# A change to a kernel

A Trainium2 kernel in Tile for eight cores. Each change is traced through the code before it is run; then its result is given, and at the end why.

## The inputs

From the reference program:

~~~python
D_MODEL = 1024
BATCH = 1
SEQ = 1024
DEPTH = 1
D_MIX = D_MODEL
D_CONV = D_MIX // 2
CONV_GROUPS = 8
D_GLA = D_MIX - D_CONV
GLA_HEADS = 4
HEAD_V = D_GLA // GLA_HEADS
HEAD_K = HEAD_V // 2
D_GLA_K = GLA_HEADS * HEAD_K
GATE_RANK = 16
GATE_NORMALIZER = 16.0
CHUNK = 64
D_FF = 2816
CONV_WIDTH = 3
EPS = 1e-6
SPLIT_SIZES = (D_CONV, D_CONV, D_CONV,
               D_GLA_K, D_GLA_K, D_GLA, D_GLA,
               GATE_RANK, GATE_RANK)
D_IN = sum(SPLIT_SIZES)
kernel_name = "hybrid_shortconv_gla_convffn_encoder"
_drawn_inputs = setup_float32
def setup_float32(seed: int = 0) -> dict:
    key = jax.random.key(0)
    ks = jax.random.split(key, 20)
    f32 = jnp.float32
    nrm = lambda k, shape, scale: jax.random.normal(k, shape, f32) * scale
    gain = lambda k, shape: 1.0 + 0.05 * jax.random.normal(k, shape, f32)
    return {
        "x": jax.random.normal(ks[0], (BATCH, SEQ, D_MODEL), f32),
        "norm_mix_pre": gain(ks[1], (DEPTH, D_MODEL)),
        "norm_mix_post": gain(ks[2], (DEPTH, D_MODEL)),
        "norm_ffn_pre": gain(ks[3], (DEPTH, D_MODEL)),
        "norm_ffn_post": gain(ks[4], (DEPTH, D_MODEL)),
        "w_in": nrm(ks[5], (DEPTH, D_MODEL, D_IN), D_MODEL ** -0.5),
        "conv_a": nrm(ks[6], (DEPTH, CONV_WIDTH, D_CONV), CONV_WIDTH ** -0.5),
        "gate_up_fwd": nrm(ks[7], (DEPTH, GATE_RANK, D_GLA_K), GATE_RANK ** -0.5),
        "gate_bias_fwd": nrm(ks[8], (DEPTH, D_GLA_K), 0.1),
        "gate_up_bwd": nrm(ks[9], (DEPTH, GATE_RANK, D_GLA_K), GATE_RANK ** -0.5),
        "gate_bias_bwd": nrm(ks[10], (DEPTH, D_GLA_K), 0.1),
        "gla_head_norm": gain(ks[11], (DEPTH, HEAD_V)),
        "w_out": nrm(ks[12], (DEPTH, D_MIX, D_MODEL), D_MIX ** -0.5),
        "w_up": nrm(ks[13], (DEPTH, D_MODEL, 2 * D_FF), D_MODEL ** -0.5),
        "conv_ffn": nrm(ks[14], (DEPTH, CONV_WIDTH, 2 * D_FF), CONV_WIDTH ** -0.5),
        "w_down": nrm(ks[15], (DEPTH, D_FF, D_MODEL), D_FF ** -0.5),
    }
def setup_float32(seed=0):
    import zlib
    import numpy as np
    out = dict(_drawn_inputs(seed))
    spreads = {}
    factors = {'gate_bias_fwd': 4.621, 'gate_bias_bwd': 4.306}
    for name, (base, spread) in spreads.items():
        noise = np.random.default_rng([zlib.crc32(name.encode()), seed]).standard_normal(out[name].shape)
        drawn = base * np.exp(spread * noise) if base else spread * noise
        out[name] = jnp.asarray(drawn.astype(out[name].dtype))
    for name, factor in factors.items():
        out[name] = (out[name] * factor).astype(out[name].dtype)
    return out
def setup_inputs():
    return {k: jnp.asarray(v).astype(jnp.bfloat16) for k, v in setup_float32(0).items()}
~~~

## The kernel

This version passes the check below.

~~~python
import math
import concourse.bass as bass
from concourse import mybir
from concourse.libnrt import (
    TRN2_NUM_CORES_PER_NODE,
    PhysicalAddress,
    get_dma_mask_from_physical,
    logical_to_physical_core_id,
)
from concourse.kernels.custom_comms.operand import DstId, remote_transfer
BF = mybir.dt.bfloat16
F32 = mybir.dt.float32
ACT = mybir.ActivationFunctionType
OP = mybir.AluOpType
ET = mybir.EngineType
P = 128
T = 1024
D = 1024
KT = 8
DFF = 2816
HF = DFF // 2
NF = HF // P
EPS = 1e-6
OWN = 130
OWX = 132
def input_shard_spec():
    return {
        "gate_up_fwd": (None, None, ("core_a", "core_b")),
        "gate_up_bwd": (None, None, ("core_a", "core_b")),
        "gate_bias_fwd": (None, ("core_a", "core_b")),
        "gate_bias_bwd": (None, ("core_a", "core_b")),
    }
class Peers:
    def __init__(self, arm):
        self.r = arm.logical % 8
        self.base = arm.logical - self.r
        self.par = arm.node_id_4 & 1
        self.me = arm.pa.phys
    def phys(self, r):
        return logical_to_physical_core_id(self.base + r, self.par, trn_type="TRN2")
    def mask(self, r):
        return get_dma_mask_from_physical(self.me, self.phys(r))
    def mask_from(self, a, b):
        return get_dma_mask_from_physical(self.phys(a), self.phys(b))
    def send(self, r, mask, sem, src, dst):
        pa = PhysicalAddress.from_phys(self.phys(r))
        return remote_transfer(
            dst_ids=[DstId(rid=pa.rid, pnc=pa.pnc)],
            dma_engine_mask=mask,
            remote_sem=sem.sem,
            src=src,
            dst=dst,
        )
    def spread(self, n=2):
        taken, masks = 0, {}
        order = sorted(range(8), key=lambda d: bin(self.mask(d)).count("1"))
        for d in order:
            free = self.mask(d) & ~taken
            mine = [e for e in range(16) if free >> e & 1][:n]
            assert len(mine) == n
            masks[d] = sum(1 << e for e in mine)
            taken |= masks[d]
        return masks
def kernel(tc, ins, outs):
    nc = tc.nc
    x = ins["x"][0]
    w_in = ins["w_in"][0]
    w_out = ins["w_out"][0]
    w_up = ins["w_up"][0]
    w_down = ins["w_down"][0]
    out = outs[0][0]
    groups = [list(range(8))]
    pid = nc.partition_id()
    head = pid // 2
    u = pid % 2
    import contextlib
    with contextlib.ExitStack() as st:
        st.enter_context(nc.allow_low_precision("bf16 operands"))
        st.enter_context(nc.allow_non_contiguous_dma("weight column slices"))
        const = st.enter_context(tc.sbuf_pool(name="const", bufs=1))
        wts = st.enter_context(tc.sbuf_pool(name="wts", bufs=1))
        act = st.enter_context(tc.sbuf_pool(name="act", bufs=1))
        work = st.enter_context(tc.sbuf_pool(name="work", bufs=2))
        psum = st.enter_context(tc.psum_pool(name="ps", bufs=8))
        def ps(shape, dt=F32):
            return psum.tile(shape, dt, tag="ps", name="ps")
        mst = contextlib.ExitStack()
        mix = mst.enter_context(tc.sbuf_pool(name="mix", bufs=1))
        def after(inst, other):
            tc.add_manual_dep(
                inst.ins, other.ins.name,
                mybir.DependencyInfo(mybir.DependencyClass.Sync, mybir.DependencyReason.DATA),
                reason="bounded prefetch",
            )
        xts = [mix.tile([P, D], BF, tag="xt", bufs=8, name="xt") for _ in range(8)]
        xw = act.tile([P, D], BF, name="xw")
        prowA = const.tile([10, P], BF, name="prowA")
        wr = mix.tile([P, KT, 224], BF, tag="wr", name="wr")
        w_in_k = w_in.rearrange("(k p) c -> p k c", p=P)
        for i in range(8):
            nc.sync.dma_start(out=xts[i][:], in_=x[i * P:(i + 1) * P, :])
            if i == 0:
                nc.sync.dma_start(out=prowA[0:8, :], in_=ins["norm_mix_pre"][0].rearrange("(k p) -> k p", p=P))
            if i == 1:
                nc.sync.dma_start(out=wr[:, :, 0:64], in_=w_in_k[:, :, bass.ds(pid * 64 + 2048, 64)])
                nc.sync.dma_start(out=wr[:, :, 64:96], in_=w_in_k[:, :, 3072:3104])
        nc.sync.dma_start(out=wr[:, :, 160:224], in_=w_in_k[:, :, bass.ds(head * 64 + 1792, 64)])
        nc.sync.dma_start(out=wr[:, :, 96:160], in_=w_in_k[:, :, bass.ds(head * 64 + 1536, 64)])
        nc.sync.dma_start(out=xw[:], in_=x[bass.ds(pid * P, P), :])
        nc.scalar.preload_act_table_set("natural_log_exp_and_others")
        warm = mix.tile([P, D], BF, tag="junk", bufs=1, name="junk")
        nc.vector.memset(warm[:], 0.0)
        wps = ps([P, 512])
        for _ in range(4):
            nc.tensor.matmul(wps[:], warm[:, 0:P], warm[:, 0:512], start=True, stop=True)
        ident = const.tile([P, P], BF, name="ident")
        nc.gpsimd.memset(ident[:], 1.0)
        nc.gpsimd.affine_select(
            out=ident[:], in_=ident[:], pattern=[[1, P]], compare_op=OP.is_equal,
            fill=0.0, base=0, channel_multiplier=-1,
        )
        prow = const.tile([102, P], BF, name="prow")
        gup = const.tile([32, P], BF, name="gup")
        nc.gpsimd.memset(gup[:], 0.0)
        gp = nc.gpsimd
        gp.dma_start(out=prowA[8:9, 0:64], in_=ins["gate_bias_fwd"][0:1, :])
        gp.dma_start(out=prowA[8:9, 64:128], in_=ins["gate_bias_bwd"][0:1, :])
        gp.dma_start(out=gup[0:16, 0:64], in_=ins["gate_up_fwd"][0])
        gp.dma_start(out=gup[16:32, 64:128], in_=ins["gate_up_bwd"][0])
        gp.dma_start(out=prowA[9:10, :], in_=ins["gla_head_norm"][0:1, :])
        w2 = wts.tile([P, KT, 2048], BF, tag="wbig", name="w2")
        cf = ins["conv_ffn"][0]
        rows = [
            (66, 78, ins["conv_a"][0].rearrange("t (k p) -> (t k) p", p=P)),
            (78, 86, ins["norm_mix_post"][0].rearrange("(k p) -> k p", p=P)),
            (86, 94, ins["norm_ffn_pre"][0].rearrange("(k p) -> k p", p=P)),
            (94, 102, ins["norm_ffn_post"][0].rearrange("(k p) -> k p", p=P)),
        ]
        for t in range(3):
            rows.append((11 * t, 11 + 11 * t, cf[t, bass.ds(u * HF, HF)].rearrange("(k p) -> k p", p=P)))
            rows.append((33 + 11 * t, 44 + 11 * t, cf[t, bass.ds(u * HF + DFF, HF)].rearrange("(k p) -> k p", p=P)))
        for c0, s0 in ((1536, 2560), (1792, 2816), (0, 512), (512, 1024), (1024, 0), (256, 768), (768, 1280), (1280, 256)):
            nc.sync.dma_start(out=w2[:, :, c0:c0 + 256], in_=w_in_k[:, :, s0:s0 + 256])
            for a, b, src in rows[:2]:
                nc.sync.dma_start(out=prow[a:b, :], in_=src)
            rows = rows[2:]
        dgp = const.tile([P, KT, P], BF, name="dgp")
        wo = wts.tile([P, KT, D], BF, tag="wmid", name="wo")
        wo_v = w_out.rearrange("(k p) c -> p k c", p=P)
        pieces = []
        for k2 in range(8):
            pieces.append(nc.sync.dma_start(out=wo[:, k2:k2 + 1, :], in_=wo_v[:, k2:k2 + 1, :]))
        wug = wts.tile([P, KT, HF], BF, name="wug")
        wuv = wts.tile([P, KT, HF], BF, name="wuv")
        w_up_k = w_up.rearrange("(k p) c -> p k c", p=P)
        def bounded(inst, n=3):
            after(inst, pieces[-n])
            pieces.append(inst)
        held = []
        for c0 in range(0, HF, 256):
            n = min(256, HF - c0)
            for wt, o0 in ((wug, 0), (wuv, DFF)):
                d_ = nc.sync.dma_start(out=wt[:, :, c0:c0 + n], in_=w_up_k[:, :, bass.ds(u * HF + (o0 + c0), n)])
                bounded(d_)
                if len(pieces) == 9:
                    held.append(d_)
        ones_d = const.tile([P, P], BF, name="ones_d")
        nc.vector.memset(ones_d[:], 1.0 / D)
        ones_e = const.tile([P, P], BF, name="ones_e")
        nc.vector.memset(ones_e[:], 1.0 / P)
        sgn = const.tile([P, 2], F32, name="sgn")
        nc.vector.memset(sgn[0:64, 0:1], 1.0 / 16)
        nc.vector.memset(sgn[64:128, 0:1], -1.0 / 16)
        nc.vector.memset(sgn[0:64, 1:2], -1.0 / 16)
        nc.vector.memset(sgn[64:128, 1:2], 1.0 / 16)
        epsc = const.tile([P, 1], F32, name="epsc")
        nc.vector.memset(epsc[:], EPS)
        mhalf = const.tile([P, 2], F32, name="mhalf")
        nc.vector.memset(mhalf[:], -0.5)
        lnq = const.tile([P, 1], F32, name="lnq")
        nc.vector.memset(lnq[:], math.log(0.125))
        g_pre_t = const.tile([P, 8], F32, name="g_pre_t")
        g_pre = g_pre_t[:]
        pB = const.tile([P, 2], F32, name="pB")
        bias = pB[:, 0:1]
        hnorm = pB[:, 1:2]
        def gpre():
            ptp = ps([P, 8], BF)
            nc.tensor.transpose(ptp[:], prowA[0:8, :], ident[0:8, 0:8])
            nc.vector.tensor_copy(g_pre_t[:], ptp[:])
        def biases():
            ptb = ps([P, 10], BF)
            nc.tensor.transpose(ptb[:], prowA[:], ident[0:10, 0:10])
            nc.vector.tensor_copy(pB[:], ptb[:, 8:10])
        def rsqrt(dst, src, eps, tmp=None):
            t_ = dst if tmp is None else tmp
            nc.scalar.activation(t_, src, ACT.Ln, bias=epsc[:] if eps else 0.0)
            nc.scalar.activation(dst, t_, ACT.Exp, scale=-0.5)
        o_got = act.tile([P, 4, OWN], BF, name="o_got")
        h2 = act.tile([P, KT, OWN], BF, name="h2")
        g_got = act.tile([P, NF, P], BF, name="g_got")
        cst = st.enter_context(contextlib.ExitStack())
        cc = cst.enter_context(
            tc.collective(replica_groups=groups, shared_outs=[o_got[:], h2[:], g_got[:]], sems=3)
        )
        s_o, s_h, s_g = cc.sems
        def arms():
            return tc.SwitchCoreId([ET.Pool], n=TRN2_NUM_CORES_PER_NODE)
        wa = wts.tile([P, KT, 224], BF, name="wa")
        def wv():
            nc.vector.tensor_tensor(
                wa[:, :, 0:96], wr[:, :, 0:96], g_pre.unsqueeze(2).broadcast_to([P, KT, 96]), OP.mult)
        def wqk():
            nc.gpsimd.tensor_tensor(
                wa[:, :, 96:224], wr[:, :, 96:224], g_pre.unsqueeze(2).broadcast_to([P, KT, 128]), OP.mult)
        dup = const.tile([P, 2, 2, 64], BF, name="dup")
        for a in range(2):
            nc.gpsimd.tensor_copy(dup[:, a, :, :], ident[:, 64 * a:64 * a + 64].unsqueeze(1).broadcast_to([P, 2, 64]))
        xT = act.tile([P, KT, T + 4], BF, tag="xT", name="xT")
        nc.vector.memset(xT[:, :, 0:2], 0.0)
        nc.vector.memset(xT[:, :, T + 2:T + 4], 0.0)
        ms = const.tile([P, 9], F32, name="ms")
        rs = const.tile([P, 9], F32, name="rs")
        rs2 = const.tile([P, 8], F32, name="rs2")
        vtok = mix.tile([P, 8, 64], BF, name="vtok")
        lrT = mix.tile([32, T + 1], BF, name="lrT")
        nc.vector.memset(lrT[:, 0:1], 0.0)
        X = mix.tile([P, T], F32, name="X")
        Xc = X[:].rearrange("p (c t) -> p c t", t=P)
        q_in = mix.tile([P, T], BF, name="q_in")
        k_in = mix.tile([P, T], BF, name="k_in")
        ktok = mix.tile([P, 8, P], BF, name="ktok")
        lnx = const.tile([P, 9], F32, name="lnx")
        qk = [None] * 4
        lrps = [None] * 2
        vls = [None] * 8
        grs = [None] * 8
        lrts = [None] * 8
        def stats(i, eng=nc.scalar):
            src = xts[i] if i < 8 else xw
            vec = eng is nc.vector
            junk = mix.tile([P, D], BF, tag="junkv" if vec and i < 8 else "junk", bufs=1, name="junk")
            if vec:
                nc.vector.scalar_tensor_tensor(junk[:], src[:], 1.0 / D, src[:], OP.mult, OP.mult, accum_out=ms[:, i:i + 1])
            else:
                nc.scalar.activation(junk[:], src[:], ACT.Square, scale=1.0 / 32, accum_out=ms[:, i:i + 1])
        def roots(i, n=1):
            rsqrt(rs[:, i:i + n], ms[:, i:i + n], EPS, tmp=lnx[:, i:i + n])
        def rootp(i):
            nc.gpsimd.tensor_scalar(lnx[:, i:i + 2], ms[:, i:i + 2], EPS, 0.0, OP.add, OP.add)
            nc.gpsimd.tensor_tensor(rs[:, i:i + 2], lnx[:, i:i + 2], mhalf[:], OP.pow)
        def root2(i):
            nc.gpsimd.tensor_tensor(rs2[:, i:i + 2], rs[:, i:i + 2], rs[:, i:i + 2], OP.mult)
        def transp(i):
            xt = xts[i]
            tp = ps([P, KT, P], BF)
            for k in range(KT):
                nc.tensor.transpose(tp[:, k, :], xt[:, k * P:(k + 1) * P], ident[:])
            nc.vector.tensor_copy(xT[:, :, 2 + i * P:2 + (i + 1) * P], tp[:])
        def vlm(i):
            if i % 2 == 0:
                vt_ = ps([P, 192 + P])
                vls[i] = vls[i + 1] = vt_[:, 0:192].rearrange("p (a c) -> p a c", a=2)
                grs[i] = grs[i + 1] = vt_[:, 192:192 + P]
            vl = vls[i][:, i % 2, :]
            for k in range(KT):
                nc.tensor.matmul(vl, xT[:, k, 2 + i * P:2 + (i + 1) * P], wa[:, k, 0:96], start=k == 0, stop=k == KT - 1)
        def gram(i):
            for k in range(KT):
                xc = xT[:, k, 2 + i * P:2 + (i + 1) * P]
                nc.tensor.matmul(grs[i], xc, xc, start=k == 0, stop=k == KT - 1)
        def gdiag(i):
            gd = mix.tile([P, P], BF, tag="gd", bufs=2, name="gd")
            nc.vector.scalar_tensor_tensor(gd[:], grs[i], 1.0 / D, ident[:], OP.mult, OP.mult, accum_out=ms[:, i:i + 1])
        def lrt_(i):
            lrt = mix.tile([P, 32], BF, tag="lrt", bufs=3, name="lrt")
            nc.scalar.activation(lrt[:], vls[i][:, i % 2, 64:96], ACT.Copy, scale=rs[:, i:i + 1])
            lrts[i] = lrt
        def vt(i):
            nc.vector.tensor_tensor(
                vtok[:, i:i + 2, :], vls[i][:, :, 0:64], rs2[:, i:i + 2].unsqueeze(2).broadcast_to([P, 2, 64]), OP.mult)
        def lrm(i):
            hf = i // 4
            if i % 4 == 0:
                lrps[hf] = ps([32, 512], BF)
            nc.tensor.transpose(lrps[hf][:, (i % 4) * P:(i % 4 + 1) * P], lrts[i][:], ident[:])
            if i % 4 == 3:
                nc.scalar.copy(lrT[:, 1 + hf * 512:1 + (hf + 1) * 512], lrps[hf][:])
        kqp, kqs = [None] * 2, [None] * 2
        def kqm(hf, k0, k1):
            if k0 == 0:
                kqp[hf] = ps([P, 512])
            for k in range(k0, k1):
                nc.tensor.matmul(
                    kqp[hf][:], wa[:, k, 96:224],
                    xT[:, k, 2 + hf * 512:2 + (hf + 1) * 512], start=k == 0, stop=k == KT - 1)
        def kqc(hf):
            kqs[hf] = mix.tile([P, 512], BF, tag="kqs", bufs=2, name="kqs")
            nc.scalar.copy(kqs[hf][:], kqp[hf][:])
        def kqd(hf):
            for a in (1, 0):
                qk[2 * hf + a] = ps([P, 512])
                nc.tensor.matmul(qk[2 * hf + a][:], dup[:, a, :, :].rearrange("p d f -> p (d f)"), kqs[hf][:], start=True, stop=True)
        pres = [None] * 2
        eqk = [None] * 2
        def prem(hf):
            pre = ps([P, 512])
            nc.tensor.matmul(pre[0:64, :], gup[:, 0:64], lrT[:, 1 + hf * 512:513 + hf * 512], start=True, stop=True)
            nc.tensor.matmul(pre[64:128, :], gup[:, 64:128], lrT[:, hf * 512:512 + hf * 512], start=True, stop=True)
            pres[hf] = pre
        abs_, mns = [None] * 2, [None] * 2
        def gate_abs(hf):
            ab = mix.tile([P, 512], F32, tag="ab", bufs=2, name="ab")
            nc.scalar.activation(ab[:], pres[hf][:], ACT.Abs, bias=bias)
            abs_[hf] = ab
        def gate_ex(hf):
            nc.scalar.activation(abs_[hf][:], abs_[hf][:], ACT.Exp, scale=-1.0)
        def gate_ln(hf):
            nc.scalar.activation(abs_[hf][:], abs_[hf][:], ACT.Ln, bias=1.0)
        def gate_min(hf):
            mn = mix.tile([P, 512], F32, tag="mn", bufs=2, name="mn")
            nc.vector.tensor_scalar(mn[:], pres[hf][:], bias, 0.0, OP.add, OP.min)
            mns[hf] = mn
        def gate_scan(hf):
            sl = slice(hf * 512, (hf + 1) * 512)
            mn = mns[hf]
            nc.vector.tensor_tensor_scan(
                X[:, sl], mn[:], abs_[hf][:], 0.0 if hf == 0 else X[:, 511:512], OP.add, OP.subtract)
        def gate_dd(hf):
            dd = mns[hf][:].rearrange("p (c t) -> p c t", t=P)
            nc.vector.tensor_tensor(
                dd, Xc[:, 4 * hf:4 * hf + 4, :],
                Xc[:, 4 * hf:4 * hf + 4, 64:65].broadcast_to([P, 4, P]), OP.subtract,
            )
        eks, eqs = [None] * 2, [None] * 2
        def gate_ek(hf):
            eks[hf] = mix.tile([P, 512], BF, tag="ee", bufs=4, name="ek")
            nc.scalar.activation(eks[hf][:], mns[hf][:], ACT.Exp, scale=sgn[:, 1:2])
        def gate_eq(hf):
            eqs[hf] = mix.tile([P, 512], BF, tag="ee", bufs=4, name="eq")
            nc.scalar.activation(eqs[hf][:], mns[hf][:], ACT.Exp, scale=sgn[:, 0:1], bias=lnq[:])
        def kscaled(hf):
            sl = slice(hf * 512, (hf + 1) * 512)
            nc.vector.tensor_tensor(k_in[:, sl], qk[2 * hf + 1][:], eks[hf][:], OP.mult)
        def qscaled(hf):
            sl = slice(hf * 512, (hf + 1) * 512)
            nc.vector.tensor_tensor(q_in[:, sl], qk[2 * hf][:], eqs[hf][:], OP.mult)
        def ktm(hf):
            kt = ps([P, 4, P], BF)
            for c in range(4):
                nc.tensor.transpose(kt[:, c, :], k_in[:, (4 * hf + c) * P:(4 * hf + c + 1) * P], ident[:])
            nc.scalar.copy(ktok[:, 4 * hf:4 * hf + 4, :], kt[:])
        am = mix.tile([P, 2, 8, P], BF, tag="wr", name="am")
        scs = {}
        def scm(hf, d):
            sc = ps([P, 4, P])
            for c in range(4):
                cs = slice((4 * hf + c) * P, (4 * hf + c + 1) * P)
                nc.tensor.matmul(sc[:, c, :], k_in[64 * d:64 * d + 64, cs], q_in[64 * d:64 * d + 64, cs], start=True, stop=True)
            scs[hf, d] = sc
        def amc(hf, d):
            dst = am[:, d, 4 * hf:4 * hf + 4, :]
            if d == 0 or hf == 0:
                nc.scalar.copy(dst, scs[hf, d][:])
            else:
                nc.vector.tensor_copy(dst, scs[hf, d][:])
            sg = 1 if d == 0 else -1
            nc.gpsimd.affine_select(
                out=dst, in_=dst, pattern=[[0, 4], [sg, P]], compare_op=OP.is_ge,
                fill=0.0, base=0, channel_multiplier=-sg,
            )
        hO = act.tile([P, KT, OWX], BF, name="hO")
        xo = act.tile([P, KT, OWX], BF, name="xo")
        ms0 = const.tile([P, OWN], F32, name="ms0")
        emr = const.tile([P, OWN], BF, name="emr")
        rown = const.tile([P, OWX], F32, name="rown")
        def own_x():
            nc.gpsimd.tensor_copy(xo[:], xT[:, :, bass.ds(pid * P, OWX)])
            sq = mix.tile([P, KT, OWX], BF, tag="junk", bufs=1, name="junk")
            nc.vector.tensor_tensor(sq[:], xo[:], xo[:], OP.mult)
            nc.gpsimd.tensor_tensor(hO[:], xo[:], g_pre.unsqueeze(2).broadcast_to([P, KT, OWX]), OP.mult)
            return sq
        def own_ms(sq):
            msp = ps([P, OWX])
            for k in range(KT):
                nc.tensor.matmul(msp[:], ones_d[:], sq[:, k, :], start=k == 0, stop=k == KT - 1)
            return msp
        def own_ln(msp):
            nc.scalar.activation(rown[:], msp[:], ACT.Ln, bias=epsc[:])
        def own_exp(msp):
            nc.scalar.activation(rown[:], rown[:], ACT.Exp, scale=-0.5)
        def own_m(msp):
            nc.scalar.activation(ms0[:], msp[:, 1:131], ACT.Identity, bias=epsc[:])
        def own_scale():
            nc.gpsimd.tensor_tensor(hO[:], hO[:], rown[:].unsqueeze(1).broadcast_to([P, KT, OWX]), OP.mult)
        arg = const.tile([P, 2, 8], F32, name="arg")
        fac = const.tile([P, 2, 8], F32, name="fac")
        dec = const.tile([P, 8], F32, name="dec")
        kvs = mix.tile([P, 8, 64], F32, tag="ab", bufs=2, name="ab")
        sp = mix.tile([P, 8, 64], BF, name="sp")
        osb = mix.tile([P, 8, OWN], BF, tag="junkv", bufs=1, name="junk")[0:64, :, :]
        def args():
            nc.gpsimd.tensor_tensor(arg[0:64, 0, 1:8], Xc[0:64, 1:8, 64], Xc[0:64, 0:7, 127], OP.subtract)
            nc.gpsimd.tensor_tensor(arg[64:128, 0, 0:7], Xc[64:128, 0:7, 64], Xc[64:128, 1:8, 0], OP.subtract)
            nc.gpsimd.tensor_tensor(arg[0:64, 1, :], Xc[0:64, :, 127], Xc[0:64, :, 64], OP.subtract)
            nc.gpsimd.tensor_tensor(arg[64:128, 1, ::-1], Xc[64:128, :, 0], Xc[64:128, :, 64], OP.subtract)
        def facs():
            nc.scalar.activation(fac[:], arg[:], ACT.Exp, scale=sgn[:, 0:1])
        def decs():
            nc.gpsimd.tensor_tensor(dec[0:64, :], fac[0:64, 0, :], fac[0:64, 1, :], OP.mult)
            nc.gpsimd.tensor_tensor(dec[64:128, :], fac[64:128, 0, ::-1], fac[64:128, 1, :], OP.mult)
        kvh = []
        def kvm(hf):
            if hf == 0:
                kvh.append(ps([P, 8, 64]))
            kv = kvh[0]
            for c in range(4 * hf, 4 * hf + 4):
                nc.tensor.matmul(kv[0:64, c, :], ktok[:, c, 0:64], vtok[:, c, :], start=True, stop=True)
                nc.tensor.matmul(kv[64:128, 7 - c, :], ktok[:, c, 64:128], vtok[:, c, :], start=True, stop=True)
        def states(fills):
            kv = kvh[0]
            nc.vector.tensor_tensor(kvs[:], kv[:], fac[:, 1, :].unsqueeze(2).broadcast_to([P, 8, 64]), OP.mult)
            for n in range(1, 7):
                nc.vector.scalar_tensor_tensor(kvs[:, n, :], kvs[:, n - 1, :], dec[:, n:n + 1], kvs[:, n, :], OP.mult, OP.add)
                if n < 5:
                    spc(n - 1)
                fills[n]()
            nc.vector.tensor_tensor(
                sp[0:64, 5:8, :], kvs[0:64, 4:7, :], fac[0:64, 0, 5:8].unsqueeze(2).broadcast_to([64, 3, 64]), OP.mult)
            nc.vector.tensor_tensor(
                sp[64:128, 0:3, :], kvs[64:128, 6:3:-1, :], fac[64:128, 0, 0:3].unsqueeze(2).broadcast_to([64, 3, 64]), OP.mult)
        def spc(n):
            nc.scalar.mul(sp[0:64, n + 1, :], kvs[0:64, n, :], fac[0:64, 0, n + 1:n + 2])
            nc.scalar.mul(sp[64:128, 6 - n, :], kvs[64:128, n, :], fac[64:128, 0, 6 - n:7 - n])
        ops_ = [None] * 2
        def om(hf):
            op = ps([64, 4, P])
            for c in range(4):
                cc_ = 4 * hf + c
                nc.tensor.matmul(op[:, c, :], vtok[:, cc_, :], am[:, 0, cc_, :], start=c == 0, stop=False, skip_group_check=True)
                nc.tensor.matmul(op[:, c, :], vtok[:, cc_, :], am[:, 1, cc_, :], start=False, stop=False, skip_group_check=True)
            ops_[hf] = op
        def oi(hf):
            op = ops_[hf]
            for c in range(4):
                cc_ = 4 * hf + c
                cs = slice(cc_ * P, (cc_ + 1) * P)
                nc.tensor.matmul(op[:, c, :], sp[:, cc_, :], q_in[:, cs], start=False, stop=True, skip_group_check=True)
        def oc(hf):
            op = ops_[hf]
            if hf == 0:
                cp = nc.scalar.copy
                cp(osb[0:64, 0:4, 1:129], op[:])
                cp(osb[0:64, 1:5, 0], op[:, :, 127])
                return cp(osb[0:64, 0:3, 129], op[:, 1:4, 0])
            cp = nc.vector.tensor_copy
            cp(osb[0:64, 4:8, 1:129], op[:])
            cp(osb[0:64, 5:8, 0], op[:, 0:3, 127])
            return cp(osb[0:64, 3:7, 129], op[:, :, 0])
        yT = act.tile([P, KT, OWN], BF, name="yT")
        cv = act.tile([P, 4, 3, OWX], BF, name="cv")
        mcv = act.tile([P, 4, OWX], BF, name="mcv")
        dg = act.tile([P, 3, 4, P], BF, name="dg")
        sgo = act.tile([P, 4, OWN], BF, name="sgo")
        pT = const.tile([P, 102], F32, name="pT")
        pgs = [None] * 2
        egs = [None] * 2
        def params():
            ptp2 = ps([P, 102], BF)
            nc.tensor.transpose(ptp2[:], prow[:], ident[0:102, 0:102])
            nc.vector.tensor_copy(pT[:], ptp2[:])
        def convm(j):
            pj = ps([P, 3, OWX])
            for a in range(3):
                c0 = 512 * a + j * P
                for k in range(KT):
                    nc.tensor.matmul(pj[:, a, :], w2[:, k, c0:c0 + P], hO[:, k, :], start=k == 0, stop=k == KT - 1)
            nc.scalar.copy(cv[:, j, :, :], pj[:])
            nc.gpsimd.tensor_tensor(mcv[:, j, :], cv[:, j, 0, :], cv[:, j, 1, :], OP.mult)
        def diag(j, n):
            for t in range(3):
                nc.gpsimd.tensor_tensor(
                    dg[:, t, j:j + n, :], ident[:].unsqueeze(1).broadcast_to([P, n, P]),
                    pT[:, 66 + 4 * t + j:66 + 4 * t + j + n].unsqueeze(2).broadcast_to([P, n, P]), OP.mult)
        def convt(j, n):
            yp = ps([P, n, OWN])
            for jj in range(n):
                for t in range(3):
                    nc.tensor.matmul(yp[:, jj, :], dg[:, t, j + jj, :], mcv[:, j + jj, t:t + OWN], start=t == 0, stop=t == 2)
            nc.vector.tensor_tensor(yT[:, j:j + n, :], yp[:], cv[:, j:j + n, 2, 1:131], OP.mult)
        def gom(j2):
            pg = ps([P, 2, OWN])
            for jj in range(2):
                c0 = 1536 + (2 * j2 + jj) * P
                for k in range(KT):
                    nc.tensor.matmul(pg[:, jj, :], w2[:, k, c0:c0 + P], hO[:, k, 1:131], start=k == 0, stop=k == KT - 1)
            pgs[j2] = pg
        def goa(j2):
            eg = work.tile([P, 2, OWN], F32, tag="eg", bufs=2, name="eg")
            nc.scalar.activation(eg[:], pgs[j2][:], ACT.Abs)
            nc.scalar.activation(eg[:], eg[:], ACT.Exp, scale=-1.0)
            nc.scalar.activation(eg[:], eg[:], ACT.Ln, bias=1.0)
            egs[j2] = eg
        def gob(j2):
            eg, pg = egs[j2], pgs[j2]
            nc.vector.scalar_tensor_tensor(eg[:], pg[:], 0.0, eg[:], OP.min, OP.subtract)
            nc.scalar.activation(eg[:], eg[:], ACT.Exp)
        def goc(j2):
            nc.vector.scalar_tensor_tensor(sgo[:, 2 * j2:2 * j2 + 2, :], egs[j2][:], hnorm, pgs[j2][:], OP.mult, OP.mult)
        def warmup(n):
            wt_ = ps([P, 512])
            for _ in range(n):
                nc.tensor.matmul(wt_[:], ident[:], w2[:, 0, 0:512], start=True, stop=True)
        V, A = nc.vector, nc.scalar
        with tc.manual_schedule(engines={ET.PE, ET.Activation, ET.DVE, ET.Pool}):
            nc.gpsimd.memset(arg[:], 0.0)
            nc.gpsimd.memset(sp[:], 0.0)
            nc.gpsimd.memset(osb[0:64, 0, 0:1], 0.0)
            nc.gpsimd.memset(osb[0:64, 7, OWN - 1:OWN], 0.0)
            transp(0)
            gpre()
            stats(0)
            transp(1)
            stats(1)
            rootp(0)
            root2(0)
            wv()
            transp(2)
            stats(2)
            vlm(0)
            vlm(1)
            lrt_(0)
            lrt_(1)
            transp(3)
            vlm(2)
            lrm(0)
            lrm(1)
            stats(4)
            transp(4)
            vlm(3)
            gram(3)
            gdiag(3)
            stats(6)
            rootp(2)
            root2(2)
            wqk()
            vt(0)
            transp(5)
            vlm(4)
            stats(7)
            lrt_(2)
            lrt_(3)
            transp(6)
            vlm(5)
            gram(5)
            gdiag(5)
            vt(2)
            lrm(2)
            lrm(3)
            roots(4, 2)
            transp(7)
            vlm(6)
            biases()
            prem(0)
            lrt_(4)
            lrt_(5)
            kqm(0, 0, 2)
            roots(6, 2)
            vlm(7)
            root2(4)
            sq = own_x()
            root2(6)
            lrm(4)
            lrm(5)
            gate_abs(0)
            kqm(0, 2, 4)
            lrt_(6)
            lrt_(7)
            gate_ex(0)
            gate_min(0)
            lrm(6)
            lrm(7)
            msp = own_ms(sq)
            gate_ln(0)
            gate_scan(0)
            prem(1)
            gate_abs(1)
            own_ln(msp)
            kqm(0, 4, 8)
            gate_ex(1)
            own_exp(msp)
            own_scale()
            kqm(1, 0, 8)
            gate_ln(1)
            own_m(msp)
            gate_min(1)
            gate_dd(0)
            gate_scan(1)
            kqc(0)
            gate_ek(0)
            kqc(1)
            gate_eq(0)
            kqd(0)
            kqd(1)
            gate_dd(1)
            args()
            gate_ek(1)
            gate_eq(1)
            facs()
            decs()
            nc.gpsimd.tensor_scalar(emr[:], ms0[:], EPS, 0.0, OP.mult, OP.add)
            kscaled(0)
            vt(4)
            kscaled(1)
            qscaled(0)
            vt(6)
            qscaled(1)
            gom(0)
            ktm(0)
            params()
            ktm(1)
            scm(0, 0)
            scm(0, 1)
            diag(0, 2)
            kvm(0)
            kvm(1)
            amc(0, 0)
            amc(0, 1)
            scm(1, 0)
            scm(1, 1)
            gom(1)
            g_post, g_ffn = pT[:, 78:86], pT[:, 86:94]
            ones_x = const.tile([P, KT, P], BF, name="ones_x")
            ones_z = const.tile([P, KT, P], BF, name="ones_z")
            gpf = const.tile([P, KT], F32, name="gpf")
            xog = act.tile([P, KT, OWN], BF, name="xog")
            side = []
            for m in range(KT):
                side.append((ones_x[:, m, :], ones_d[:], g_post[:, m:m + 1], 2.0))
                side.append((ones_z[:, m, :], ones_d[:], g_post[:, m:m + 1], g_post[:, m:m + 1]))
            def fill(n, eng=nc.vector):
                for _ in range(min(n, len(side))):
                    dst, src, a, b = side.pop(0)
                    eng.tensor_scalar(dst, src, a, b, OP.mult, OP.mult)
            def xogp(a, b):
                for m in range(a, b):
                    nc.gpsimd.tensor_scalar(xog[:, m, :], xo[:, m, 1:131], g_ffn[:, m:m + 1], 0.0, OP.mult, OP.add)
            nop = lambda: None
            states({1: lambda: amc(1, 0), 2: lambda: amc(1, 1), 3: nop, 4: nop, 5: nop, 6: nop})
            fill(8)
            nc.gpsimd.tensor_tensor(gpf[:], g_post, g_ffn, OP.mult)
            convm(0)
            om(0)
            om(1)
            goa(0)
            oi(0)
            oi(1)
            oc(0)
            oc_last = oc(1)
            after(held[0], oc_last)
            diag(2, 2)
            for arm in arms():
                pe = Peers(arm)
                masks = pe.spread()
                hh, uu = pe.r // 2, pe.r % 2
                cc.remote_dma_fused([
                    pe.send(d, masks[d], s_o, osb[0:64, d, :], o_got[64 * uu:64 * uu + 64, hh, :]) for d in range(8)
                ])
            goa(1)
            gob(0)
            gob(1)
            convm(1)
            goc(0)
            goc(1)
            xogp(0, 4)
            convm(2)
            convt(0, 2)
            convm(3)
            zps = [ps([P, 3, OWN]) for _ in range(3)]
            grp = ((0, 3), (3, 3), (6, 2))
            def zm(g, ks):
                g0, gn = grp[g]
                for m in range(gn):
                    for k in ks:
                        nc.tensor.matmul(
                            zps[g][:, m, :], wo[:, k, (g0 + m) * P:(g0 + m + 1) * P], yT[:, k, :],
                            start=m == 0 and k == 0, stop=k == KT - 1, skip_group_check=True)
            cc.wait_inc(s_o, 16, acquire=[o_got[:]])
            osq = act.tile([P, 4, OWN], BF, name="osq")
            og = act.tile([P, 4, OWN], BF, name="og")
            rh = act.tile([P, 4, OWN], BF, name="rh")
            osq_i = nc.vector.tensor_tensor(osq[:], o_got[:], o_got[:], OP.mult)
            pms = []
            for j2 in range(2):
                pm = ps([P, 2, OWN])
                for jj in range(2):
                    nc.tensor.matmul(pm[:, jj, :], ones_e[:], osq[:, 2 * j2 + jj, :], start=True, stop=False)
                    nc.tensor.matmul(pm[:, jj, :], ones_e[:], emr[:], start=False, stop=True)
                pms.append(pm)
            nc.vector.tensor_tensor(og[:], o_got[:], sgo[:], OP.mult)
            for j2 in range(2):
                lt = work.tile([P, 2, OWN], F32, tag="eg", bufs=2, name="eg")
                rsqrt(rh[:, 2 * j2:2 * j2 + 2, :], pms[j2][:], 0.0, tmp=lt[:])
            for g in range(3):
                zm(g, (0, 1))
            convt(2, 1)
            convt(3, 1)
            for k in (2, 3):
                for g in range(3):
                    zm(g, (k,))
            for j2 in range(2):
                nc.vector.tensor_tensor(
                    yT[:, 4 + 2 * j2:6 + 2 * j2, :], og[:, 2 * j2:2 * j2 + 2, :], rh[:, 2 * j2:2 * j2 + 2, :], OP.mult)
            xogp(4, KT)
            fill(8)
        mst.close()
        ffn = st.enter_context(tc.sbuf_pool(name="ffn", bufs=1, reuse_waits="tile"))
        zg = ffn.tile([P, KT, OWN], BF, name="zg")
        zf = ffn.tile([P, KT, OWN], BF, name="zf")
        zq = ffn.tile([P, KT, OWN], BF, name="zq")
        zb = ffn.tile([P, KT, OWN], BF, name="zb")
        xz = ffn.tile([P, NF * P], BF, tag="gb", name="gb")[:, 0:KT * OWN].rearrange("p (k t) -> p k t", k=KT)
        with tc.manual_schedule(engines={ET.PE, ET.Activation, ET.DVE, ET.Pool}):
            s1, s2, s3 = ps([P, OWN]), ps([P, OWN]), ps([P, OWN])
            sums = {1: (s1, zq, lambda m: ones_d[:]), 2: (s2, xz, lambda m: ones_x[:, m, :]), 3: (s3, zq, lambda m: ones_z[:, m, :])}
            def sm(a, g):
                dst, src, w_ = sums[a]
                g0, gn = grp[g]
                for m in range(g0, g0 + gn):
                    nc.tensor.matmul(dst[:], w_(m), src[:, m, :], start=m == 0, stop=m == KT - 1)
            for g, (g0, gn) in enumerate(grp):
                zm(g, (4, 5, 6, 7))
                gs = slice(g0, g0 + gn)
                if g == 2:
                    nc.scalar.activation(zq[:, gs, :], zps[g][:, 0:gn, :], ACT.Square)
                nc.scalar.copy(zb[:, gs, :], zps[g][:, 0:gn, :])
                if g < 2:
                    nc.vector.tensor_tensor(zq[:, gs, :], zb[:, gs, :], zb[:, gs, :], OP.mult)
                nc.vector.tensor_tensor(xz[:, gs, :], zb[:, gs, :], xo[:, gs, 1:131], OP.mult)
                nc.gpsimd.tensor_tensor(zf[:, gs, :], zb[:, gs, :], gpf[:, gs].unsqueeze(2).broadcast_to([P, gn, OWN]), OP.mult)
            for a, g in ((1, 0), (3, 0), (2, 0), (1, 1), (3, 1), (1, 2), (3, 2), (2, 1), (2, 2)):
                sm(a, g)
            dz = const.tile([P, OWN], F32, name="dz")
            dzb = const.tile([P, OWN], BF, name="dzb")
            lnz = const.tile([P, OWN], F32, name="lnz")
            rzb = const.tile([P, OWN], BF, name="rzb")
            s0 = const.tile([P, OWN], F32, name="s0")
            nc.scalar.activation(lnz[:], s1[:], ACT.Ln, bias=epsc[:])
            nc.scalar.activation(dz[:], lnz[:], ACT.Exp, scale=0.5)
            nc.scalar.activation(dzb[:], lnz[:], ACT.Exp, scale=0.5)
            nc.vector.scalar_tensor_tensor(s0[:], s1[:], EPS, ms0[:], OP.add, OP.mult)
            nc.vector.tensor_tensor(s0[:], s0[:], s3[:], OP.add)
            s4 = const.tile([P, OWN], F32, name="s4")
            xs = ffn.tile([P, NF * P], BF, tag="ga", name="ga")[:, 0:KT * OWN].rearrange("p (k t) -> p k t", k=KT)
            def zstep(eng, a, b, add):
                if add:
                    eng.tensor_tensor(zf[:, a:b, :], zf[:, a:b, :], xs[:, a:b, :], OP.add)
                else:
                    eng.tensor_tensor(xs[:, a:b, :], xog[:, a:b, :], dzb[:].unsqueeze(1).broadcast_to([P, b - a, OWN]), OP.mult)
            zstep(nc.gpsimd, 0, 2, False)
            zstep(nc.gpsimd, 0, 2, True)
            nc.vector.tensor_tensor(s4[:], s2[:], dz[:], OP.mult)
            zstep(nc.vector, 2, 5, False)
            nc.vector.tensor_tensor(s0[:], s0[:], s4[:], OP.add)
            rx = const.tile([P, OWN], BF, name="rx")
            lnr = const.tile([P, OWN], F32, name="lnr")
            rsqrt(rx[:], s0[:], 0.0, tmp=lnr[:])
            nc.scalar.activation(rzb[:], lnz[:], ACT.Exp, scale=-0.5)
            warmup(6)
            zstep(nc.vector, 5, 8, False)
            zstep(nc.vector, 2, 5, True)
            zstep(nc.vector, 5, 8, True)
            h2o = ffn.tile([P, KT, OWN], BF, name="h2o")
            for a in range(2):
                ks = slice(4 * a, 4 * a + 4)
                h2_last = nc.vector.tensor_tensor(h2o[:, ks, :], zf[:, ks, :], rx[:].unsqueeze(1).broadcast_to([P, 4, OWN]), OP.mult)
            for g0, gn in grp:
                zp = zps[g0 // 3]
                for m in range(gn):
                    zg_last = nc.scalar.mul(zg[:, g0 + m, :], zb[:, g0 + m, :], g_post[:, g0 + m:g0 + m + 1])
            nc.scalar.preload_act_table_set("silu_and_others")
            nc.gpsimd.tensor_tensor(
                dgp[:], ident[:].unsqueeze(1).broadcast_to([P, KT, P]),
                pT[:, 94:102].unsqueeze(2).broadcast_to([P, KT, P]), OP.mult)
        x2 = ffn.tile([P, KT, P], BF, name="x2")
        x2t = ffn.tile([P, D], BF, name="x2t")
        all_a = ffn.tile([P, 4, D], BF, name="all_a")
        all_b = ffn.tile([P, 4, D], BF, name="all_b")
        for arm in arms():
            pe = Peers(arm)
            cc.remote_dma_fused([pe.send(pe.r ^ 1, pe.mask(pe.r ^ 1), s_h, h2o[:], h2[:])])
        cc.wait_inc(s_h, 16, acquire=[h2[:]])
        wda = wts.tile([P, 16, D], BF, tag="wbig", name="wda")
        wdb = wts.tile([P, 6, D], BF, tag="wmid", name="wdb")
        def wd(k):
            return wda[:, k, :] if k < 16 else wdb[:, k - 16, :]
        for k in range(2 * NF):
            first = u * HF + k * P if k < NF else HF - u * HF + (k - NF) * P
            d_ = nc.sync.dma_start(out=wd(k), in_=w_down[bass.ds(first, P), :])
            bounded(d_, 4)
            if k == 0:
                after(d_, zg_last)
        g_own = ffn.tile([P, NF * P], BF, tag="ga", name="ga")[:].rearrange("p (k t) -> p k t", k=NF)
        g_oth = ffn.tile([P, NF * P], BF, tag="gb", name="gb")[:].rearrange("p (k t) -> p k t", k=NF)
        ups = {}
        def up_own(i, half):
            wt = (wug, wuv)[half]
            up = ps([P, 2, OWN])
            for k in range(KT):
                nc.tensor.matmul(up[:, 0, :], wt[:, k, i * P:(i + 1) * P], h2o[:, k, :], start=k == 0, stop=k == KT - 1, skip_group_check=True)
            ups[i, half] = up
        def up_peer(i, half):
            wt = (wug, wuv)[half]
            up = ups[i, half]
            for k in range(KT):
                nc.tensor.matmul(up[:, 1, :], wt[:, k, i * P:(i + 1) * P], h2[:, k, :], start=k == 0, stop=k == KT - 1, skip_group_check=True)
        for i in range(3):
            for half in range(2):
                up_own(i, half)
        for t_, e_ in ((all_a, nc.vector), (all_b, nc.gpsimd)):
            after(e_.memset(t_[:].rearrange("p a b -> p (a b)").bitcast(F32), 0.0), h2_last)
        nc.vector.tensor_tensor(x2[:], zg[:, :, 1:129], rzb[:, 1:129].unsqueeze(1).broadcast_to([P, KT, P]), OP.mult)
        xp = ps([P, D], BF)
        for m in range(KT):
            nc.tensor.transpose(xp[:, m * P:(m + 1) * P], x2[:, m, :], ident[:])
        nc.vector.tensor_tensor(x2t[:], xp[:], xw[:], OP.add)
        for i in range(NF):
            us = []
            for half in range(2):
                if i >= 3:
                    up_own(i, half)
                up_peer(i, half)
                up = ups[i, half]
                b0 = 33 * half + i
                w = [pT[:, b0 + 11 * t:b0 + 11 * t + 1] for t in range(3)]
                cu = ffn.tile([P, 2, P], F32, tag="cu%d" % half, bufs=2, name="cu")
                nc.scalar.activation(cu[:], up[:, :, 1:129], ACT.Copy, scale=w[1])
                if half == 1 and i < 8:
                    cw = ffn.tile([P, 2, P], BF, tag="cw", bufs=2, name="cw")
                    nc.scalar.activation(cw[:], up[:, :, 0:128], ACT.Copy, scale=w[0])
                else:
                    cw = None
                    nc.vector.scalar_tensor_tensor(cu[:], up[:, :, 0:128], w[0], cu[:], OP.mult, OP.add)
                nc.vector.scalar_tensor_tensor(cu[:], up[:, :, 2:130], w[2], cu[:], OP.mult, OP.add)
                us.append(cu)
            if cw is not None:
                nc.gpsimd.tensor_tensor(us[1][:], us[1][:], cw[:], OP.add)
            sg_ = ffn.tile([P, 2, P], F32, tag="sg", bufs=2, name="sg")
            silu_last = nc.scalar.activation(sg_[:], us[0][:], ACT.Silu)
            pool_ = nc.vector if i == NF - 1 else nc.gpsimd
            g_last = pool_.tensor_tensor(g_oth[:, i, :], sg_[:, 1, :], us[1][:, 1, :], OP.mult)
            pool_.tensor_tensor(g_own[:, i, :], sg_[:, 0, :], us[1][:, 0, :], OP.mult)
            if i in (3, 7, 10):
                a = {3: 0, 7: 4, 10: 8}[i]
                for arm in arms():
                    pe = Peers(arm)
                    cc.remote_dma_fused([
                        pe.send(pe.r ^ 1, pe.mask(pe.r ^ 1), s_g, g_oth[:, a:i + 1, :], g_got[:, a:i + 1, :])
                    ])
        cc.wait_inc(s_g, 48, acquire=[g_got[:]])
        cst.close()
        cc = cst.enter_context(tc.collective(replica_groups=groups, shared_outs=[all_a[:], all_b[:]], sems=4))
        s_f = cc.sems
        with tc.issue_after(silu_last.ins):
            nc.scalar.preload_act_table_set("natural_log_exp_and_others")
        y2 = [[ps([P, 4, 64]) for _ in range(2)] for _ in range(2)]
        st = [None] * 2
        tpp = [None] * 2
        r2 = const.tile([P, 2], F32, name="r2")
        fin = ffn.tile([P, D], BF, name="fin")
        yb = ffn.tile([P, 2, KT, 64], BF, name="yb")
        ysq = ffn.tile([P, 2, KT, 64], BF, name="ysq")
        yr = ffn.tile([P, 512], BF, name="yr")
        alls = (all_a, all_b)
        def down(h, k0, k1):
            for k in range(k0, k1):
                src = (g_own[:, k, 64 * h:64 * h + 64] if k < NF else g_got[:, k - NF, 64 * h:64 * h + 64])
                for m in range(KT):
                    nc.tensor.matmul(
                        y2[h][m // 4][:, m % 4, :], wd(k)[:, m * P:(m + 1) * P], src,
                        start=k == 0 and m % 4 == 0, stop=k == 2 * NF - 1, skip_group_check=True)
        def evac(h):
            nc.vector.tensor_copy(yb[:, h, 0:4, :], y2[h][0][:])
            nc.scalar.activation(ysq[:, h, 4:8, :], y2[h][1][:], ACT.Square)
            nc.vector.tensor_copy(yb[:, h, 4:8, :], y2[h][1][:])
            nc.scalar.activation(ysq[:, h, 0:4, :], y2[h][0][:], ACT.Square)
        def turn(h):
            rows = slice(64 * h, 64 * h + 64)
            st[h] = ps([P, 1])
            tpp[h] = [ps([P, 512]) for _ in range(2)]
            for m in range(4):
                nc.tensor.matmul(tpp[h][0][rows, m * P:(m + 1) * P], yb[:, h, m, :], dgp[:, m, :], start=True, stop=True)
            for m in (4, 5, 6, 7, 0, 1, 2, 3):
                nc.tensor.matmul(st[h][rows, :], ysq[:, h, m, :], ones_d[:, 0:1], start=m == 4, stop=m == 3)
            for m in range(4, KT):
                nc.tensor.matmul(tpp[h][1][rows, (m - 4) * P:(m - 3) * P], yb[:, h, m, :], dgp[:, m, :], start=True, stop=True)
        def last(h):
            rows = slice(64 * h, 64 * h + 64)
            rsqrt1_ = r2[rows, 0:1]
            nc.scalar.activation(r2[rows, 1:2], st[h][rows, :], ACT.Ln, bias=epsc[rows, :])
            nc.scalar.activation(rsqrt1_, r2[rows, 1:2], ACT.Exp, scale=-0.5)
            nc.scalar.activation(yr[rows, :], tpp[h][1][rows, :], ACT.Copy, scale=rsqrt1_)
            nc.vector.scalar_tensor_tensor(fin[rows, 0:512], tpp[h][0][rows, :], rsqrt1_, x2t[rows, 0:512], OP.mult, OP.add)
            nc.vector.tensor_tensor(fin[rows, 512:1024], yr[rows, :], x2t[rows, 512:1024], OP.add)
        def give(h):
            rows = slice(64 * h, 64 * h + 64)
            for arm in arms():
                pe = Peers(arm)
                if pe.r != 0:
                    q = pe.r % 2
                    cc.remote_dma_fused([
                        pe.send(0, pe.mask(0), s_f[2 * h + q], fin[rows, :], alls[h][64 * q:64 * q + 64, pe.r // 2, :])
                    ])
                elif h == 0:
                    cc.wait_entry_barrier(synchronizes=[])
        ov = out.rearrange("(j q h t) f -> h q t j f", j=4, q=2, h=2)
        def store(h):
            nc.sync.dma_start(out=ov[h, 0, :, 0, :], in_=fin[64 * h:64 * h + 64, :])
            for q in range(2):
                for arm in arms():
                    pe = Peers(arm)
                    if pe.r == 0:
                        n = sum(bin(pe.mask_from(a, 0)).count("1") for a in range(q, 8, 2) if a)
                        cc.wait_inc(s_f[2 * h + q], n, acquire=[alls[h][64 * q:64 * q + 64, :, :]])
                j0 = 1 - q
                nc.sync.dma_start(out=ov[h, q, :, j0:4, :], in_=alls[h][64 * q:64 * q + 64, j0:4, :])
        with tc.manual_schedule(engines={ET.PE, ET.Activation, ET.DVE}):
            down(0, 0, NF)
            down(1, 0, 6)
            down(0, NF, 2 * NF)
            evac(0)
            down(1, 6, NF)
            turn(0)
            last(0)
            down(1, NF, 2 * NF)
            evac(1)
            turn(1)
            last(1)
        for h in range(2):
            give(h)
        for h in range(2):
            store(h)
~~~

## The check

Each version is built for the chip and then run in the instruction-level simulator with its race detector on. The run must end, and the outputs must be finite and agree with the reference within bounds. A version can fail by a data race, a semaphore race, a deadlock, NaN or inf, wrong values, a read of memory that it has not written, or a refusal by the build. The simulator fills memory that was never written with NaN and refuses most reads of bytes that still belong to an earlier tile. Tile gives a tile its slot at its first write; tiles of one tag take their slots in the order in which the code first writes them, while other ready work may be reordered; a deadlock over slots is found when the kernel is built. The race detector takes semaphore waits and drains, with what follows from them, as order. Queue order serves between TensorE's matmuls and transposes, except in the row-tile case below; on another engine it does not order a compute instruction's write after an earlier compute instruction's read, whatever the distance. It also counts as data races, when nothing orders them, two engines on one PSUM bank and 32-partition quadrant, reads included; two matmuls from different row tiles of one tiling mode into one bank and quadrant; and two Pool instructions in which different Q7 cores both read or both write the same 16 partitions, the cores being counted from each operand's start partition. A wait on an engine's compute instruction covers its earlier compute instructions. Most reads of SBUF or PSUM bytes last written under another tensor's name are refused, padding included.

## Change 1, to the kernel above

~~~diff
--- before.py
+++ after.py
@@ -234,7 +234,6 @@
         qk = [None] * 4
         lrps = [None] * 2
         vls = [None] * 8
-        grs = [None] * 8
         lrts = [None] * 8
         def stats(i, eng=nc.scalar):
             src = xts[i] if i < 8 else xw
@@ -259,19 +258,10 @@
             nc.vector.tensor_copy(xT[:, :, 2 + i * P:2 + (i + 1) * P], tp[:])
         def vlm(i):
             if i % 2 == 0:
-                vt_ = ps([P, 192 + P])
-                vls[i] = vls[i + 1] = vt_[:, 0:192].rearrange("p (a c) -> p a c", a=2)
-                grs[i] = grs[i + 1] = vt_[:, 192:192 + P]
+                vls[i] = vls[i + 1] = ps([P, 2, 96])
             vl = vls[i][:, i % 2, :]
             for k in range(KT):
                 nc.tensor.matmul(vl, xT[:, k, 2 + i * P:2 + (i + 1) * P], wa[:, k, 0:96], start=k == 0, stop=k == KT - 1)
-        def gram(i):
-            for k in range(KT):
-                xc = xT[:, k, 2 + i * P:2 + (i + 1) * P]
-                nc.tensor.matmul(grs[i], xc, xc, start=k == 0, stop=k == KT - 1)
-        def gdiag(i):
-            gd = mix.tile([P, P], BF, tag="gd", bufs=2, name="gd")
-            nc.vector.scalar_tensor_tensor(gd[:], grs[i], 1.0 / D, ident[:], OP.mult, OP.mult, accum_out=ms[:, i:i + 1])
         def lrt_(i):
             lrt = mix.tile([P, 32], BF, tag="lrt", bufs=3, name="lrt")
             nc.scalar.activation(lrt[:], vls[i][:, i % 2, 64:96], ACT.Copy, scale=rs[:, i:i + 1])
@@ -284,8 +274,8 @@
             if i % 4 == 0:
                 lrps[hf] = ps([32, 512], BF)
             nc.tensor.transpose(lrps[hf][:, (i % 4) * P:(i % 4 + 1) * P], lrts[i][:], ident[:])
-            if i % 4 == 3:
-                nc.scalar.copy(lrT[:, 1 + hf * 512:1 + (hf + 1) * 512], lrps[hf][:])
+        def lrcp(hf):
+            nc.scalar.copy(lrT[:, 1 + hf * 512:1 + (hf + 1) * 512], lrps[hf][:])
         kqp, kqs = [None] * 2, [None] * 2
         def kqm(hf, k0, k1):
             if k0 == 0:
@@ -532,64 +522,64 @@
             lrt_(0)
             lrt_(1)
             transp(3)
+            stats(3)
             vlm(2)
             lrm(0)
             lrm(1)
             stats(4)
             transp(4)
-            vlm(3)
-            gram(3)
-            gdiag(3)
-            stats(6)
             rootp(2)
             root2(2)
-            wqk()
-            vt(0)
+            vlm(3)
+            stats(5)
             transp(5)
             vlm(4)
-            stats(7)
             lrt_(2)
             lrt_(3)
+            vt(0)
             transp(6)
             vlm(5)
-            gram(5)
-            gdiag(5)
-            vt(2)
             lrm(2)
             lrm(3)
             roots(4, 2)
+            stats(6)
             transp(7)
+            vt(2)
             vlm(6)
             biases()
+            lrcp(0)
             prem(0)
+            stats(7, V)
+            kqm(0, 0, 2)
             lrt_(4)
             lrt_(5)
-            kqm(0, 0, 2)
+            vlm(7)
+            wqk()
+            sq = own_x()
             roots(6, 2)
-            vlm(7)
             root2(4)
-            sq = own_x()
             root2(6)
+            lrt_(6)
+            lrt_(7)
             lrm(4)
             lrm(5)
+            kqm(0, 2, 4)
             gate_abs(0)
-            kqm(0, 2, 4)
-            lrt_(6)
-            lrt_(7)
-            gate_ex(0)
             gate_min(0)
             lrm(6)
             lrm(7)
+            lrcp(1)
+            gate_ex(0)
             msp = own_ms(sq)
-            gate_ln(0)
-            gate_scan(0)
             prem(1)
             gate_abs(1)
+            gate_ln(0)
             own_ln(msp)
+            own_exp(msp)
+            own_scale()
+            gate_scan(0)
             kqm(0, 4, 8)
             gate_ex(1)
-            own_exp(msp)
-            own_scale()
             kqm(1, 0, 8)
             gate_ln(1)
             own_m(msp)
@@ -601,6 +591,7 @@
             kqc(1)
             gate_eq(0)
             kqd(0)
+            gom(0)
             kqd(1)
             gate_dd(1)
             args()
@@ -615,7 +606,6 @@
             qscaled(0)
             vt(6)
             qscaled(1)
-            gom(0)
             ktm(0)
             params()
             ktm(1)
~~~

### Trace

1. Hunks, in the diff's order.
   - `grs` goes.
   - `vlm` takes `ps([P, 2, 96])`, one bank, 768 bytes per partition.
   - `gram` and `gdiag` go, and with them tag `gd`.
   - The copy inside `lrm` at `i % 4 == 3` becomes `lrcp(hf)`, which reads `lrps[hf]` and writes `lrT`.
   - The schedule is reordered. `stats(3)` and `stats(5)` are added on ScalarE. `stats(6)` moves. `stats(7)` becomes `stats(7, V)`, tag `junkv`. `wqk()` moves to after `vlm(7)`. `kqm(0, 0, 2)` moves ahead of `lrt_(4)`. `lrt_(6)` and `lrt_(7)` move ahead of `lrm(4)`. `lrcp` calls, `own_exp`, `own_scale` and `gate_scan(0)` move.
   - `gom(0)` moves from after `qscaled(1)` to between `kqd(0)` and `kqd(1)`.

2. Is any removed name still used? `grs` was read only in `gram` and `gdiag`, both deleted, with all four calls (`gram(3)`, `gdiag(3)`, `gram(5)`, `gdiag(5)`). Nothing dangles.

3. Does every `ms` column still get a writer before it is read? Column 0 comes from `stats(0)` and 1 from `stats(1)`, both before `rootp(0)`. Columns 2 and 3 come from `stats(2)` and the new `stats(3)`, before `rootp(2)`. Columns 4 and 5 come from `stats(4)` and `stats(5)`, before `roots(4, 2)`. Columns 6 and 7 come from `stats(6)` and `stats(7, V)`, before `roots(6, 2)`. The `rs2` pairs: `root2(0)` precedes `vt(0)`, `root2(2)` precedes `vt(2)`, and `root2(4)` and `root2(6)` precede `vt(4)` and `vt(6)`. All are covered in code order.

4. `vlm` in one bank: `vlm(0)` writes columns 0:96 and `vlm(1)` columns 96:192. The `start` of `vlm(1)` clears the written-bits of the whole bank, but group 0 has closed at k=7 and its data stays, since only bits are cleared (the Trainium skill's PSUM page). For the middle pairs, `vlm(2)` ends before `vlm(3)` begins and `vlm(4)` before `vlm(5)`; for the last, `vlm(6)` ends before `vlm(7)`. The groups never interleave.

5. `lrcp(0)` stands before `prem(0)`, which reads `lrT[:, 1:513]` and `lrT[:, 0:512]`; column 0 is memset earlier. `lrcp(1)` stands after `lrm(7)` and before `prem(1)`. The four transposes that each copy reads come first: `lrm(0..3)`, then `lrm(4..7)`. This closes.

6. Tag `lrt`, `bufs=3`. The write order is 0,1,2,3,4,5,6,7. `lrt_(3)` takes a slot after `lrm(0)` has released one. `lrt_(6)` needs the slot of 3, read by `lrm(3)`, already issued. `lrt_(7)` needs the slot of 4, and `lrm(4)` now comes after `lrt_(7)` in the code. Does that lock? `lrm(4)` is on TensorE, behind `vlm(7)`, and needs `lrt_(4)` and a bank, not `lrt_(7)`. ScalarE would wait while TensorE goes on. By per-engine order this is no cycle; whether the builder resolves it is not printed.

7. Tag `junkv`, `bufs=1`. `stats(7, V)` takes `tag="junkv" if vec and i < 8`: vec is true and 7 < 8, so it asks for the single `junkv` slot. Who else holds that tag? `osb = mix.tile([P, 8, OWN], BF, tag="junkv", bufs=1, name="junk")[0:64, :, :]`. Before the change `stats` was never called with VectorE, so `osb` was alone in the tag. Which of the two is written first now?

8. The schedule begins with `nc.gpsimd.memset(osb[0:64, 0, 0:1], 0.0)` and `nc.gpsimd.memset(osb[0:64, 7, OWN - 1:OWN], 0.0)`, which the diff leaves in place. These are the first writes of `osb`, so `osb` takes the slot at the top. The new `junk` tile is first written in `stats(7, V)`, far later in the code, so it is second in the tag and must wait until `osb` is released.

9. When is `osb` released? After all its accessors: the copies in `oc(0)` and `oc(1)`, and the send `pe.send(d, masks[d], s_o, osb[0:64, d, :], ...)`. `oc(1)` runs `cp = nc.vector.tensor_copy` on VectorE, whose order under `manual_schedule` is that of the code, so it stands behind `stats(7, V)`. The data chain agrees: `stats(7, V)` writes `ms[:, 7:8]`; `roots(6, 2)` reads it; `lrt_(7)` scales by `rs[:, 7:8]`; `lrm(7)`, `lrcp(1)`, `prem(1)`, the gates, `q_in`, `om` and `oi` follow, then `oc(1)`. So `stats(7, V)` waits for the release of `osb`, the release waits for `oc(1)`, and `oc(1)` waits for `stats(7, V)`. With one slot there is no way round it, on any schedule. Slot cycles are found when the kernel is built.

10. `wqk` and `kqm`. `kqm(0, 0, 2)` multiplies by `wa[:, k, 96:224]` for k = 0 and 1. The only writer of those columns is `wqk()`, `nc.gpsimd.tensor_tensor(wa[:, :, 96:224], ...)`; `wv()` writes only 0:96. The new order is `stats(7, V)`, `kqm(0, 0, 2)`, `lrt_(4)`, `lrt_(5)`, `vlm(7)`, `wqk()`. The read stands before the write in the code, so dependency tracking gives a write after read, and the matmul would read bytes never written. This is a second certain fault, but one met only when the program runs.

11. `own_x` and tag `junk`: `sq` follows `stats(6)` in the single `junk` slot, and that tile is released once its activation ends. `own_x` comes after `transp(7)`, so all of `xT` is written. The `am` tile in tag `wr` is first written in `amc(0, 0)`, after `wqk`'s last read of `wr`. `kvs` is third in `ab`, after both gate tiles. No cycle appears there.

12. `gate_abs(1)` now stands before `gate_ln(0)`: the two `ab` slots hold hf 0 and 1 together, and `bufs=2` suffices. `gate_scan(0)` follows `gate_ln(0)` and `gate_min(0)`. `own_scale` follows `own_exp`.

13. `gom(0)` earlier: it reads `hO[:, k, 1:131]`, scaled by `own_scale` before it, and holds one bank until `goc(0)`. The eight banks around it hold the four `qk` tiles and `pg`. The kqp banks are freed by `kqc`, `msp` by `own_m`, and the gate banks by `gate_abs` and `gate_min`. At most five are held when `kqd(1)` ends, so there is room.

14. Weighing. Two faults are certain: the `junkv` slot cycle of steps 7 to 9, and the read of `wa[:, 0:2, 96:224]` before `wqk()` of step 10. The first is met in the build, while slots are given out; the second needs a run in the simulator. The forecast is a deadlock over the slot shared by `osb` and the scratch of `stats(7, V)`, with an unwritten read behind it if the build ever got through.

Verdict before the run: it deadlocks (chance of passing: 2 in 100).

### Result

The version deadlocked.

~~~text
concourse.bass_interp.DeadlockException: Deadlock detected!
Tile junk_459 (needed by I-460, InstTensorScalarPtr from kernel.py::243) is waiting for a slot of tag 'junkv' of pool 'mix' (bufs=1); all of that tag's slots are held by junk_258.
If the tiles on a line above must be live at the same time, raise bufs= for their tag or give some of them another tag.
Core 0, ins I-194, InstDMACopy from kernel.py::163 deadlocked waiting for instruction I-765, InstTensorCopy from kernel.py::449 to complete in instruction I-194
Core 0, ins I-195, InstDMACopy from kernel.py::163 deadlocked waiting for instruction I-194, InstDMACopy from kernel.py::163 to start in instruction I-195
Core 0, ins I-196, InstDMACopy from kernel.py::163 deadlocked waiting for instruction I-195, InstDMACopy from kernel.py::163 to start in instruction I-196
Core 0, ins I-200, InstDMACopy from kernel.py::163 deadlocked waiting for instruction I-197, InstDMACopy from concourse/ker
~~~

## Trying a fix

Steps 7 to 9 found it: junk_459 is the scratch of `stats(7, V)`, junk_258 is `osb`, and I-765 is the last copy of `oc(1)`. A repair must let the scratch take `junkv` first. Step 10's fault, `wqk()` after its reader, is mended too.

~~~diff
--- before.py
+++ after.py
@@ -506,6 +506,4 @@
             nc.gpsimd.memset(arg[:], 0.0)
             nc.gpsimd.memset(sp[:], 0.0)
-            nc.gpsimd.memset(osb[0:64, 0, 0:1], 0.0)
-            nc.gpsimd.memset(osb[0:64, 7, OWN - 1:OWN], 0.0)
             transp(0)
             gpre()
@@ -551,13 +549,15 @@
             prem(0)
             stats(7, V)
+            wqk()
             kqm(0, 0, 2)
             lrt_(4)
             lrt_(5)
             vlm(7)
-            wqk()
             sq = own_x()
             roots(6, 2)
             root2(4)
             root2(6)
+            nc.gpsimd.memset(osb[0:64, 0, 0:1], 0.0)
+            nc.gpsimd.memset(osb[0:64, 7, OWN - 1:OWN], 0.0)
             lrt_(6)
             lrt_(7)
~~~

The scratch of `stats(7, V)` has one accessor, so `osb` can follow it in the slot, long before `oc(0)`. `wqk()` now precedes `kqm(0, 0, 2)`, and no other Pool instruction changes place against it. No space is added. The open risk is `lrt_(7)`, which waits for `lrm(4)` behind it in the code; TensorE needs nothing from `lrt_(7)` to reach `lrm(4)`. PSUM peaks at seven banks by recount. A pass is likely. Chance of passing: 84 in 100.

The patched version passed the check.

The run confirms that this order of `junkv` and of `wqk()` builds and passes, though not on a chip; the hunks were not tested apart. The patch cures the slot cycle and keeps the change. The `osb` memsets lose their early place and may wait for the scratch. "A repair must let the scratch take `junkv` first" is too narrow: the message names two other ways, more `bufs` or another tag. "no other Pool instruction changes place against it" is false: both memsets now follow `wqk()`.

## Why change 1 failed

A tag with `bufs=1` passes its slot on in the order of first writes, and only after the earlier tile's every accessor. The order of first writes comes from the check's text; the message shows the slot still held by `osb`. Before the change every `stats` call ran on ScalarE and took tag `junk`, which left `osb` alone in `junkv`, so its early memsets did no harm.

On a chip. The build stops while the instructions are being ordered, so no program exists and nothing reaches a chip.

The trace in hindsight. Steps 7 to 9 decided it. Step 13 is false: "At most five are held when `kqd(1)` ends". Recounted, it is seven: four `qk` tiles, `pg`, and the two `vlm` tiles that `vt(4)` and `vt(6)` have yet to read. Seven of eight still fit.

The read in step 10 of `wa[:, 0:2, 96:224]` before `wqk()` never ran, since the build stopped first, and the patched version does not have it. Step 6 left the builder's handling of `lrt_(7)` before `lrm(4)` open. The patched version keeps that order and passes, which settles it.

To carry over. When a changed call selects another branch of a conditional tag, list every tile of that tag with its first write and its accessors. With `bufs=1`, check that no accessor of the earlier tile depends on, or queues behind, the later tile's first write.
